# A change to a kernel

A Trainium2 kernel in raw Bass. Each change is traced through the code before it is run; then its result is given, and at the end why.

## The inputs

From the reference program:

~~~python
D_MODEL = 1024
BATCH = 1
SEQ = 512
DEPTH = 1
DEC_BATCH = 8
DEC_SEQ = 4
PAST_LEN = 2048
PAGE_SIZE = 128
HEAD_DIM = 64
D_ATT = D_MODEL
N_ATT_HEADS = D_ATT // HEAD_DIM
D_SSM = D_MODEL
N_SSM_HEADS = D_SSM // HEAD_DIM
N_SSM_GROUPS = 2
D_STATE = 128
CONV_WIDTH = 4
CONV_DIM = D_SSM + 2 * N_SSM_GROUPS * D_STATE
SSD_CHUNK = 128
D_MIX = D_ATT + D_SSM
DILATED_CONFIGS = ((128, 1), (512, 4), (2048, 16))
MAX_WINDOW = 2048
ATT_BLOCK = 128
PEER_HEADS = 8
PEER_NKEYS = 128
PEER_EXPERTS = PEER_NKEYS * PEER_NKEYS
PEER_TOPK = 16
PEER_DKEY = 256
PEER_BLOCK = 128
LN_EPS = 1e-5
RMS_EPS = 1e-5
ALPHA = (2 * DEPTH) ** 0.25
BETA = (8 * DEPTH) ** -0.25
Q_OFF = 0
K_OFF = D_ATT
V_OFF = 2 * D_ATT
Z_OFF = 3 * D_ATT
XBC_OFF = Z_OFF + D_SSM
DT_OFF = XBC_OFF + CONV_DIM
N_IN = DT_OFF + N_SSM_HEADS
kernel_name = 'hybrid_ssd_dilated_peer_step'
~~~

The reference program's inputs, by name, type and shape:

~~~text
x_prompt: float32 [1, 512, 1024]
x_sample: float32 [8, 4, 1024]
cache_k: float32 [1, 8, 2048, 16, 64]
cache_v: float32 [1, 8, 2048, 16, 64]
state_conv: float32 [1, 8, 3, 1536]
state_ssm: float32 [1, 8, 16, 64, 128]
w_in: float32 [1, 1024, 5648]
conv_w: float32 [1, 1536, 4]
conv_b: float32 [1, 1536]
dt_bias: float32 [1, 16]
a_log: float32 [1, 16]
d_skip: float32 [1, 16]
ssm_norm_g: float32 [1, 1024]
w_out: float32 [1, 2048, 1024]
ln1_g: float32 [1, 1024]
ln1_b: float32 [1, 1024]
peer_wq: float32 [1, 1024, 2048]
peer_keys: float32 [1, 2, 128, 128]
peer_u: float32 [1, 16384, 1024]
peer_v: float32 [1, 16384, 1024]
ln2_g: float32 [1, 1024]
ln2_b: float32 [1, 1024]
~~~

## The kernel

This version passes the check below. Parts that the changes do not touch are left out, as marked.

~~~python
import math
from contextlib import ExitStack
import numpy as np
import concourse.bass as bass
from concourse import mybir
F32 = mybir.dt.float32
U32 = mybir.dt.uint32
F32R = mybir.dt.float32r
I32 = mybir.dt.int32
ALU = mybir.AluOpType
ACT = mybir.ActivationFunctionType
AX = mybir.AxisListType
P = 128
# ... lines 14 to 20 left out
TILES = QT + 1
# ... lines 22 to 32 left out
PH, PK, TOPK = 8, 128, 16
# ... lines 34 to 38 left out
GRP = 4
# ... lines 40 to 53 left out
def constants():
# ... lines 55 to 64 left out
    cols = {
# ... lines 66 to 70 left out
        "iota": np.broadcast_to(np.arange(P, dtype=np.float32), (P, P)),
# ... lines 72 to 74 left out
    at, parts = {}, []
    n = 0
    for name, a in cols.items():
        at[name] = (n, a.shape[1])
        parts.append(a)
        n += a.shape[1]
    return at, np.ascontiguousarray(np.concatenate(parts, 1).astype(np.float32)), prompt_bias, np.ascontiguousarray(sample_bias)
CONST_AT, CONST_TABLE, PROMPT_BIAS, SAMPLE_BIAS = constants()
CONST_W = CONST_TABLE.shape[1]
class Steps:
    def __init__(self, sem):
        self.sem, self.base, self.n = sem, 0, 0
    def __call__(self, instruction):
        instruction.then_inc(self.sem, 1)
        self.n += 1
        return self.base + self.n
    def wait(self, eng):
        eng.wait_ge(self.sem, self.base + self.n)
    def enter(self, i, per):
        self.outer, self.per = self.base + self.n, per
        self.base, self.n = self.outer + i * per, 0
    def leave(self, count):
        assert self.n == self.per, (self.n, self.per)
        self.base, self.n = self.outer + count * self.per, 0
def layer(nc, t):
    ctx = ExitStack()
    with ctx:
        def sem(name):
            return ctx.enter_context(nc.semaphore(name))
        KW = 256
        overlays = []
        def overlay(at, *dims, kind=F32):
            n = len(overlays)
            with nc.sbuf_tensor(f"under{n}", [P, int(at * KW)], F32):
                with nc.sbuf_tensor(f"overlay{n}", [P, int(np.prod(dims))], kind) as tensor:
                    overlays.append((tensor, dims))
            return shaped(tensor[:, :], dims)
# ... lines 112 to 119 left out
        def cut(at, *dims):
            n = int(np.prod(dims))
            assert at * KW + n <= 206 * KW, (at, dims)
            return shaped(arena[:, int(at * KW):int(at * KW) + n], dims)
# ... lines 124 to 128 left out
        def const(name):
            at, w = CONST_AT[name]
            return consts[:, at:at + w]
        ident, ones = const("ident"), const("ones")
        small = lambda at, *dims: cut(6.25 + at / KW, *dims)
# ... lines 134 to 142 left out
        xraw = overlay(44, DC, TOK)
        dtw_raw, oldconv = overlay(62, DC, H), cut(64, XF, NB * 3)
        dtw = overlay(62.5, DC, H, kind=F32R), overlay(63, DC, H, kind=F32R)
        ratio, ratio_r = cut(66, TILES, H), cut(66.5, TILES, H)
        xs = overlay(84, DC, TPAD, kind=F32R), overlay(104, DC, TPAD, kind=F32R)
        nothing = overlay(67, TPAD - TOK)
        wraw, ws = overlay(153, 4, DC, P), (overlay(169, 4, DC, P, kind=F32R), overlay(185, 4, DC, P, kind=F32R))
# ... lines 150 to 171 left out
        bank = ctx.enter_context(nc.psum_tensor("bank", [P, 8, 512], F32))
# ... lines 173 to 182 left out
        dve_chain = Steps(sem("dve_chain"))
        act_chain = Steps(sem("act_chain"))
# ... lines 185 to 196 left out
        def copy_cache(sp, side, x):
            src, dst = (("cache_k", "o_ks"), ("cache_vall", "o_vsall"))[side]
            cutout = lambda ap, lo: ap.rearrange("b s d -> b (s d)")[:, bass.ds(x * CHUNK + lo, CHUNK)]\
# ... lines 200 to 204 left out
        def sp_project(sp):
# ... lines 206 to 210 left out
            with sp.Fori(0, BLOCKS // 4) as x:
                for s in range(4):
                    sp.wait_ge(w_lo, x * 4 + (s + 1))
                    sp.dma_start(wraw[:, s], t["w_in"][bass.ds(x * 4 + s, 1)].rearrange("s p c f -> p (s c) f"))\
# ... lines 215 to 242 left out
        def pool_project(pool):
# ... lines 244 to 250 left out
            with pool.Fori(0, BLOCKS // 4) as x:
                for s in range(4):
                    pool.wait_ge(w_hi, x * 4 + (s + 1))
                    pool.tensor_tensor(ws[1][:, s], wraw[:, s], ws[0][:, s].bitcast(F32), ALU.subtract).then_inc(w_lo, 1)
        def dve_split_x(dve):
            for c in range(DC):
                dve.wait_ge(x_hi, c + 1)
                dve.tensor_tensor(xs[1][:, c, 0:TOK], xraw[:, c], xs[0][:, c, 0:TOK].bitcast(F32), ALU.subtract).then_inc(x_lo, 1)
            dve.wait_ge(x_hi, DC + 1)
            dve.tensor_tensor(dtw[1], dtw_raw, dtw[0].bitcast(F32), ALU.subtract).then_inc(x_lo, 1)
# ... lines 261 to 290 left out
        def dve_project(dve):
# ... lines 292 to 295 left out
            with dve.Fori(0, XF // 4) as x:
                for s in range(4):
                    keep(x * 4 + s, s, xbc[:, bass.ds(x * 4 + s, 1), 3:3 + TOK])
# ... lines 299 to 301 left out
            with dve.Fori(0, 4) as x:
                dve_chain.enter(x, 3 * 2 * CW)
                for s in range(4):
                    keep(x * 4 + (XF + s), s, qk[:, bass.ds(x * 4 + s, 1)])
# ... lines 306 to 308 left out
            with dve.Fori(0, VG // 2) as x:
                for n in range(2 * TILES):
                    s, i = n // TILES, n % TILES
                    dve.wait_ge(rows_ready, x * 10 + (n + 1))
                    dve.tensor_copy(vz[0:rows(i), i, bass.ds(x * 512 + s * 256, 256)], bank[0:rows(i), 4 + n % 2, 0:2 * P]).then_inc(rows_kept, 1)
        after = {}
        def dve_dt(dve):
# ... lines 316 to 323 left out
            after["abs"] = step(dve.scalar_tensor_tensor(tmpa, dt, -1.0, dt, ALU.mult, ALU.max))
# ... lines 325 to 327 left out
            after["ratio"] = step(dve.tensor_scalar(ratio, tmpb, 1.0, 1e-30, ALU.subtract, ALU.max))
# ... lines 329 to 331 left out
            step(dve.tensor_tensor(tmpa, tmpa, ratio_r, ALU.mult))
            step.wait(dve)
            dve.wait_ge(dt_made, 3)
            step(dve.tensor_tensor(tmpb, tmpb, tmpa, ALU.mult))
# ... lines 336 to 338 left out
            after["dA"] = step(dve.scalar_tensor_tensor(
                dA, dt, -1.0, negA.unsqueeze(1).to_broadcast([P, TILES, H]), ALU.mult, ALU.mult))
# ... lines 341 to 354 left out
        def convolve(dve, f, n):
# ... lines 356 to 358 left out
            o = bass.ds(f, 1)
            out = ctmp[:, n % 2]
            outs = out[:, SEQ:].rearrange("p (b w) -> p b w", w=NT)
            for k in range(CW):
# ... lines 363 to 365 left out
                if k == 0:
                    step(dve.tensor_scalar(out[:, 0:SEQ], a, w, convb[:, o], ALU.mult, ALU.add))
                    step(dve.tensor_scalar(outs, b, w, convb[:, o], ALU.mult, ALU.add))
                else:
                    dve.wait_ge(step.sem, step.base + (step.n - 1))
                    step(dve.scalar_tensor_tensor(out[:, 0:SEQ], a, w, out[:, 0:SEQ], ALU.mult, ALU.add))
                    dve.wait_ge(step.sem, step.base + (step.n - 1))
                    step(dve.scalar_tensor_tensor(outs, b, w, outs, ALU.mult, ALU.add))
        def silu(act, f):
# ... lines 375 to 377 left out
            act.activation(xc[:, bass.ds(f, 1)].rearrange("p o n -> p (o n)"), ctmp[:, n], ACT.Silu).then_inc(silu_done, 1)
# ... lines 379 to 394 left out
        def sp_bias(sp):
# ... lines 396 to 398 left out
            with sp.Fori(1, H // 2) as k:
                for s in range(2):
                    sp.wait_ge(s_free, k * 8 + (4 * s - 4 + 2))
                    sp.dma_start(bst[:, s], t["prompt_bias"][bass.ds(k * 2 + s, 1)].rearrange("h p n -> p (h n)"))\
                        .then_inc(bias_in[s], 16)
                copy_cache(sp, 1, k - 1)
        def pool_stage(pool):
            pool.wait_ge(rows_ready, VG * TILES)
            def pair(p, s):
                for dst, lo in ((qst, 0), (kst, 8)):
                    pool.tensor_copy(dst[:, s], qk[:, bass.ds(p + lo, 1), 0:SEQ].rearrange("p o n -> p (o n)")).then_inc(staged, 1)
# ... lines 410 to 416 left out
        def pe_attend(pe):
# ... lines 418 to 435 left out
            def values(n, s, r, i, u):
                pe.wait_ge(pt_kept, u + 3)
                pe.wait_ge(att_kept, u + 1)
                for kt in range(i + 1):
                    mm = pe.matmul(bank[:, 4 + n % 2, 0:E], ptst[:, n % 2, kt * P:(kt + 1) * P],
                                   vz[:, kt, bass.ds(pp * (4 * E) + (2 * s + r) * E, E)], start=(kt == 0), stop=(kt == i))
# ... lines 442 to 459 left out
        def dve_attend(dve):
            dve.sem_inc(s_free, 2)
            dve.sem_inc(att_kept, 2)
            def bias(n, s, r, i, u):
# ... lines 464 to 468 left out
                dve.scalar_tensor_tensor(sst[:, n % 2, 0:k], bank[:, n % 2, 0:k], E ** -0.5, bst[:, r, SEQ - k:SEQ],
                                         ALU.mult, ALU.add).then_inc(s_free, 1)
                dve.wait_ge(s_free, u + 3)
                dve.tensor_reduce(nmax[:, n % 4:n % 4 + 1], sst[:, n % 2, 0:k], AX.X, ALU.max, negate=True).then_inc(max_ready, 1)
            def norm(n, s, r, i, u):
# ... lines 474 to 477 left out
                dve.tensor_scalar(att[:, i, bass.ds(pp * (4 * E) + (2 * s + r) * E, E)], bank[:, 4 + n % 2, 0:E],
                                  rden[:, n % 4:n % 4 + 1], None, ALU.mult).then_inc(att_kept, 1)
# ... lines 480 to 527 left out
        def sp_samples(sp):
            sp.wait_ge(rows_kept, VG * TILES + 2)
            sp.dma_start(sbias[0:ROWS], t["sample_bias"]).then_inc(sbias_in, 16)
            def keys_of(b0, first):
                for c in range(0, DC, 2):
# ... lines 533 to 535 left out
                    sp.dma_start(kring[:, 2 * s:2 * s + 2, 0:KEYS], t["cache_kT"][bass.ds(b0, 1), c:c + 2].rearrange("b c p n -> p (b c) n"))\
# ... lines 537 to 549 left out
        def dve_samples(dve):
# ... lines 551 to 555 left out
            def place_q(s, b):
                dve.wait_ge(k_used, b * DC + DC)
                for r in range(2):
                    dst = qflat[s].rearrange("p (c w) -> p c w", w=72)
                    dve.tensor_copy(dst[E * r:E * r + E, :, NT * r:NT * r + NT],
                                    qk[E * r:E * r + E, 0:DC, bass.ds(b * NT + SEQ, NT)]).then_inc(qd_ready, 1)
            def soft(b):
                dve.wait_ge(k_used, b * DC + 3 * DC)
                dve.wait_ge(d_exp, b + 1)
                dve_chain(dve.scalar_tensor_tensor(sdec[0:ROWS, 0:KEYS].rearrange("p (h n) -> p h n", h=2), bank[0:ROWS, 0:2, 0:KH],
                                                   E ** -0.5, sbias[0:ROWS, 0:KEYS].rearrange("p (h n) -> p h n", h=2), ALU.mult, ALU.add))
                dve.scalar_tensor_tensor(sdec[0:ROWS, KEYS:KALL], bank[0:ROWS, 2, 0:NT], E ** -0.5, sbias[0:ROWS, KEYS:KALL],
                                         ALU.mult, ALU.add).then_inc(d_biased, 1)
# ... lines 569 to 573 left out
                dve.tensor_scalar(pdec[0:ROWS, :], pdec[0:ROWS, :], rden[0:ROWS, 0:1], None, ALU.mult).then_inc(d_scaled, 1)
# ... lines 575 to 578 left out
            def keep(b):
                dve.wait_ge(d_back, b + 2)
                for r in range(2):
                    src = bank[:, 3, 0:DC * TW].rearrange("p (c w) -> p c w", w=TW)
                    dve.tensor_copy(mixT[E * r:E * r + E, 0:DC, bass.ds(b * NT + SEQ, NT)],
# ... lines 584 to 604 left out
        def act_samples(act):
# ... lines 606 to 618 left out
            def values_of(b0, first):
                for n, (lo, hi, dst) in enumerate(((0, 3, vring[:, 0:3]), (3, 6, vring[:, 3:6]), (6, 7, vring2))):
                    if not first:
                        act.wait_ge(v_used, b0 * KB + (hi - KB))
                    act.dma_start(dst, t["cache_v"][bass.ds(b0, 1), lo:hi].rearrange("b k p n -> p (b k) n")).then_inc(v_in[n], 16)
                if not first:
                    act.wait_ge(d_pv, b0 + 1)
                act.dma_start(vnew[0:NT], t["o_vs"][bass.ds(b0 * NT, NT)]).then_inc(vnew_in, 16)
# ... lines 627 to 638 left out
        def pe_samples(pe):
# ... lines 640 to 643 left out
            def scores(b, s):
                pe.wait_ge(qd_ready, b * 2 + 2)
                pe.wait_ge(d_biased, b + 1)
                for c in range(DC):
# ... lines 648 to 650 left out
                    pe.matmul(bank[0:ROWS, 2, 0:NT], lhsT, qk[:, DC + c, bass.ds(b * NT + SEQ, NT)], start=(c == 0), stop=(c == DC - 1))
                    pe.matmul(bank[0:ROWS, 0, 0:KH], lhsT, kring[:, c % 4, 0:KH], start=(c == 0), stop=(c == DC - 1))
                    pe.matmul(bank[0:ROWS, 1, 0:KH], lhsT, kring[:, c % 4, KH:KEYS], start=(c == 0), stop=(c == DC - 1)).then_inc(k_used, 1)
            def tail(b, s):
# ... lines 655 to 662 left out
                for kb in range(KB + 1):
# ... lines 664 to 667 left out
                    for half in range(2):
                        m, n = slice(half * HR, (half + 1) * HR), slice(half * 512, (half + 1) * 512)
# ... lines 670 to 708 left out
            def wait(self, eng, i, name):
                eng.wait_ge(self.sem, self.counts[i, name])
# ... lines 711 to 761 left out
        def pool_ssd_run(pool):
# ... lines 763 to 765 left out
            for i in range(TILES):
                r, sfx = rows(i), "" if i < QT else "_s"
                if i == QT:
                    pool_ssd.count_done(i, "dam", pool.tensor_tensor(
                        dAm[0:r].rearrange("p (b h) -> p b h", h=H), dA[0:r, i].unsqueeze(1).to_broadcast([r, NB, H]),
                        const("seqrow")[0:r].unsqueeze(2).to_broadcast([r, NB, H]), ALU.mult))
                    for g in range(GR):
                        pool_ssd.count_done(i, f"cmask{g}", pool.tensor_tensor(
                            cm[:, g], xc[:, 10 + g, SEQ:].unsqueeze(1).to_broadcast([P, NB, NS]),
                            const("seqcol").rearrange("p (b n) -> p b n", n=NS), ALU.mult))
                for q in heads4:
# ... lines 777 to 780 left out
                    pool_ssd.count_done(i, f"X{q}", pool.tensor_tensor(
                        xsb[0:r, q % 2, :, 0:r], const("tri" + sfx)[0:r, 0:r].unsqueeze(1).to_broadcast([r, 4, r]),
                        dA[0:r, i, 4 * q:4 * q + 4].unsqueeze(2).to_broadcast([r, 4, r]), ALU.mult))
        def pe_ssd_run(pe):
            pe.wait_ge(d_out, 3 + 2 * NB)
            pe.wait_ge(silu_done, XF + 1)
            for i in range(TILES):
                r, sfx, c0 = rows(i), "" if i < QT else "_s", i * P
                def seg(q):
# ... lines 790 to 794 left out
                    pe.matmul(o, const("ntri" + sfx)[0:r, 0:r], dA[0:r, i, 4 * q:4 * q + 4].unsqueeze(2).to_broadcast([r, 4, r]),
                              start=False, stop=False)
                    pe_ssd.count_done(i, f"seg{q}", pe.matmul(o, ident[0:r, 0:r],
                                  const("hide" + sfx)[0:r, 0:r].unsqueeze(1).to_broadcast([r, 4, r]), start=False, stop=True))
# ... lines 799 to 821 left out
                pe.matmul(bank[0:r, 3, 0:H], const("tri" + sfx)[0:r, 0:r], dA[0:r, i], start=True, stop=True)
                end = ones if i < QT else const("same_s")
# ... lines 824 to 916 left out
        def dve_ssd_run(dve):
            dve.wait_ge(normg_in, 16)
            dve.wait_ge(consts_in, 96)
            for i in range(TILES):
# ... lines 921 to 927 left out
                dve_ssd.count_done(i, "wdiff", dve.tensor_tensor(wsum[0:r], bank[0:r, 3, H:2 * H], tmpa[0:r, 0], ALU.subtract))
                act_ssd.wait(dve, i, "x_kept")
                dve_ssd.count_done(i, "xdt", dve.tensor_tensor(by_head(xdt, r), by_head(xtok, r), per_head(dt[0:r, i], r), ALU.mult))
                act_ssd.wait(dve, i, "wexp")
                dve_ssd.wait(dve, i, "xdt")
                dve_ssd.count_done(i, "xw", dve.tensor_tensor(by_head(xw, r), by_head(xdt, r), per_head(wend[0:r], r), ALU.mult))
                if i == QT:
                    dve_ssd.count_done(i, "bmask", dve.tensor_tensor(
                        bm[0:r], btok[0:r].rearrange("p g n -> p (g n)").unsqueeze(1).to_broadcast([r, NB, GR * N]),
                        const("seqrow")[0:r].unsqueeze(2).to_broadcast([r, NB, GR * N]), ALU.mult))
                act_ssd.wait(dve, i, "cb_kept")
                for q in heads4:
# ... lines 940 to 944 left out
                    dve_ssd.count_done(i, f"M{q}", dve.tensor_tensor(
                        msb[0:r, q % 2, :, 0:r], esb[0:r, q % 2, :, 0:r], cbs[0:r, q // 2, 0:r].unsqueeze(1).to_broadcast([r, 4, r]), ALU.mult))
                if i < QT:
# ... lines 948 to 952 left out
                    dve_ssd.count_done(i, "hd", dve.tensor_tensor(by_head(hT[:, (i + 1) % 2], P), by_head(hT[:, i % 2], P), per_head(etot, P), ALU.mult))
# ... lines 954 to 956 left out
                else:
                    for b in seqs:
# ... lines 959 to 961 left out
                        dve_ssd.count_done(i, f"hd{b}", dve.tensor_tensor(by_head(hn[:, b % 2], P), by_head(h0[:, b % 2], P),
                                                                      per_head(decs[:, b * H:(b + 1) * H], P), ALU.mult))
# ... lines 964 to 969 left out
                dve_ssd.count_done(i, "t_inter", dve.tensor_tensor(by_head(yb, r), two_banks(0, r), per_head(eacs[0:r], r), ALU.mult))
# ... lines 971 to 975 left out
                dve_ssd.count_done(i, "xD", dve.tensor_tensor(by_head(yu, r), by_head(xtok, r), per_head(dskip[0:r], r), ALU.mult))
# ... lines 977 to 980 left out
                dve_ssd.count_done(i, "u", dve.tensor_tensor(yb[0:r], yb[0:r], zs[0:r], ALU.mult))
                act_ssd.wait(dve, i, "sq1")
                dve_ssd.count_done(i, "var", dve.tensor_scalar(rstd[0:r], ssq[0:r], 1.0 / 512, EPS, ALU.mult, ALU.add))
# ... lines 984 to 988 left out
                for g in range(GR):
                    c = slice(g * 512, (g + 1) * 512)
                    dve_ssd.count_done(i, f"n{g}", dve.scalar_tensor_tensor(yo[0:r, c], yb[0:r, c], rstd[0:r, g:g + 1], normg[0:r, c], ALU.mult, ALU.mult))
# ... lines 992 to 995 left out
        h1, h1T = cut(186, TILES, D), overlay(169, DC, TOK)
# ... lines 997 to 1000 left out
        mixed, ln_step, ln_root = sem("mixed"), Steps(sem("ln_step")), sem("ln_root")
        h_turned, h_keptT = sem("h_turned"), sem("h_keptT")
        lnm = {}
        def layer_norm(dve, n, i, dst, g, b, product, loaded):
            r, s, step = rows(i), n % 2, ln_step
            x, residual = hpre[0:r, s], loaded()
            step(dve.scalar_tensor_tensor(x.rearrange("p (b n) -> p b n", b=2), residual.rearrange("p (b n) -> p b n", b=2), ALPHA,
                                          product, ALU.mult, ALU.add))
# ... lines 1009 to 1020 left out
            step(dve.tensor_scalar(x, x, mv[0:r, s, 0:1], mv[0:r, s, 1:2], ALU.subtract, ALU.mult))
            step.wait(dve)
            step(dve.tensor_tensor(x, x, g[0:r], ALU.mult))
# ... lines 1024 to 1085 left out
        def sp_query(sp):
# ... lines 1087 to 1090 left out
            with sp.Fori(1, QF // 4) as k:
                for s in range(4):
                    sp.wait_ge(q_ready, k * 4 + (s - 3))
                    sp.dma_start(wq[:, s], t["peer_wq"][bass.ds(k * 4 + s, 1)].rearrange("f p c n -> p (f c) n")).then_inc(wq_in[s], 16)
# ... lines 1095 to 1131 left out
        def dve_query(dve):
            dve.sem_inc(s_kept, 4)
            dve.wait_ge(sall_zeroed, 1)
            with dve.Fori(0, QF // 4) as k:
                for s in range(4):
                    f = k * 4 + s
                    dve.wait_ge(s_ready, f + 3)
                    dve.tensor_copy(sall[:, 0:QT, bass.ds(f, 1)].rearrange("p i o n -> p i (o n)"),
                                    bank[:, 4 + 2 * (s % 2), :].rearrange("p (i n) -> p i n", n=P)).then_inc(s_kept, 1)
                    dve.tensor_copy(sall[0:NS, QT, bass.ds(f, 1)].rearrange("p o n -> p (o n)"), bank[0:NS, 5 + 2 * (s % 2), 0:P]).then_inc(s_kept, 1)
# ... lines 1142 to 1145 left out
        cand = cut(86, PH, TOPK, TOPK)
        cv, cu, ca = cut(94, PH, TOPK), cut(94.5, PH, TOPK).bitcast(U32), cut(95, PH, TOPK).bitcast(U32)
        caf = cut(95.5, 2, PH, TOPK)
        cb_ = cut(96.5, PH, TOPK).bitcast(U32)
        hot = cut(97, PH, TOPK, TOPK)
        chosen = cut(105, 3, PH * TOPK)
        hsum, hrec = cut(106.5, PH), cut(106.6, PH)
        slotT = cut(161.5, 3, TILES * P)
        TOP = 12 * QF // 2
        picked, gate_exp, ch_turned, ch_kept = sem("picked"), sem("gate_exp"), sem("ch_turned"), sem("ch_kept")
        topk = Steps(sem("topk"))
        PER_TILE = 1 + 5 * QF + 2 + 5 * PH + 5 + 2 * 3 + 3
        cv2 = cut(107, PH, TOPK)
        def dve_topk(dve):
            step = topk
            dve.wait_ge(s_kept, 2 * QF + 4)
            NEGBIG = -3.0e38
            fences = []
            with dve.Fori(0, TILES) as i:
                step.enter(i, PER_TILE)
                step(dve.tensor_copy(sc, sall[:, bass.ds(i, 1)].rearrange("p o f n -> p (o f) n")))
                step.wait(dve)
                def fence():
                    step.wait(dve)
                    fences.append(0)
                    dve.memset(small(900 + len(fences), 1), 0.0)
                def top16(values, width, out_v, out_i, n):
                    for k in range(2):
                        fence()
                        for f in range(n):
                            step(dve.max(out_v(f, k), values(f)))
                        fence()
                        for f in range(n):
                            step(dve.max_index(out_i(f, k), out_v(f, k), values(f)))
                        if k == 0:
                            fence()
                            for f in range(n):
                                step(dve.match_replace(values(f), out_v(f, k), values(f), NEGBIG))
                top16(lambda f: sc[:, f], PK, lambda f, k: sv[:, f, K8 * k:K8 * k + K8], lambda f, k: su[:, f, K8 * k:K8 * k + K8], QF)
                step.wait(dve)
                step(dve.tensor_copy(si, su))
                v = sv.rearrange("p (h s) k -> p h s k", s=2)
                step(dve.tensor_tensor(cand, v[:, :, 0].unsqueeze(3).to_broadcast([P, PH, TOPK, TOPK]),
                                       v[:, :, 1].unsqueeze(2).to_broadcast([P, PH, TOPK, TOPK]), ALU.add))
                step.wait(dve)
                flat = cand.rearrange("p h a b -> p h (a b)")
                top16(lambda f: flat[:, f], TOPK * TOPK, lambda f, k: cv[:, f, K8 * k:K8 * k + K8],
                      lambda f, k: cu[:, f, K8 * k:K8 * k + K8], PH)
                step.wait(dve)
                step(dve.tensor_scalar(ca, cu, 4, None, ALU.logical_shift_right))
                step(dve.tensor_scalar(cb_, cu, 15, None, ALU.bitwise_and))
                step.wait(dve)
                step(dve.tensor_copy(caf[:, 0], ca))
                step(dve.tensor_copy(caf[:, 1], cb_))
                step(dve.tensor_tensor(cv2, cv, cv[:, :, 0:1].to_broadcast([P, PH, TOPK]), ALU.subtract))
                after["shifted"] = step.outer + step.n
                step.wait(dve)
                dve.wait_ge(ch_turned, i + 1)
                iv = si.rearrange("p (h s) k -> p h s k", s=2)
                for side in range(2):
                    step(dve.tensor_tensor(hot, caf[:, side].unsqueeze(3).to_broadcast([P, PH, TOPK, TOPK]),
                                           const("iota")[:, 0:TOPK].unsqueeze(1).unsqueeze(1).to_broadcast([P, PH, TOPK, TOPK]), ALU.is_equal))
                    step.wait(dve)
                    step(dve.tensor_tensor(hot, hot, iv[:, :, side].unsqueeze(2).to_broadcast([P, PH, TOPK, TOPK]), ALU.mult))
                    step.wait(dve)
                    step(dve.tensor_reduce(chosen[:, side].rearrange("p (h k) -> p h k", k=TOPK), hot, AX.X, ALU.add))
                    step.wait(dve)
                dve.wait_ge(gate_exp, i + 1)
                step(dve.tensor_reduce(hsum, cv2, AX.X, ALU.add))
                step.wait(dve)
                step(dve.reciprocal(hrec, hsum))
                step.wait(dve)
                step(dve.tensor_tensor(chosen[:, 2].rearrange("p (h k) -> p h k", k=TOPK), cv2,
                                       hrec.unsqueeze(2).to_broadcast([P, PH, TOPK]), ALU.mult))
                step.wait(dve)
            step.leave(TILES)
        AHEAD = 12
        EARLY, SLABS = AHEAD * TILES, TOK // SLAB
        assert EARLY + SLABS * GRP == PK
        slab = [cut(10, PK, SLAB), cut(26, PK, SLAB)]
# ... lines 1226 to 1232 stand in the diff
        hot_ready, g_done, g_kept = (sem(n) for n in ("hot_ready", "g_done", "g_kept"))
        slab_stored = [sem(f"slab_stored{s}") for s in range(2)]
        GS = SLAB // 4
        GROUPS = PK // GRP
        def sp_up(sp):
            for s in range(4):
                sp.sem_inc(a_stored[s], 16)
            for s in range(2):
                sp.sem_inc(slab_stored[s], 16)
            def fetch(a, s, first=False):
                if first:
                    sp.wait_ge(q_ready, QF)
                else:
                    sp.wait_ge(u_lo, a - 3)
                sp.dma_start(uraw[:, s], t["peer_u"][bass.ds(a, 1)].rearrange("a p c n -> p (a c) n")).then_inc(u_in[s], 16)
            def keep(a, s, g):
                sp.wait_ge(gelu_done, a + 3)
                sp.dma_start(t["act"][bass.ds(g, 1), :, s].rearrange("g p n -> p (g n)"), aring[:, s]).then_inc(a_stored[s], 16)
            for s in range(4):
                fetch(s, s, True)
            with sp.Fori(0, EARLY // 4) as x:
                for s in range(4):
                    fetch(x * 4 + (s + 4), s)
                    keep(x * 4 + s, s, x)
            def keep_slab(n, s):
                sp.wait_ge(g_kept, n * GS + (GS + 2))
                sp.dma_start(t["gate"][bass.ds(n, 1)].rearrange("s p a n -> p (s a) n"), slab[s]).then_inc(slab_stored[s], 16)
            def last_rows(n, more=True):
                for s in range(4):
                    if more:
                        fetch(n * 4 + (EARLY + s + 4), s)
                    keep(n * 4 + (EARLY + s), s, n + EARLY // 4)
            last_rows(0)
            sp_first_group(sp)
            with sp.Fori(0, (SLABS - 3) // 2) as x:
                for s in range(2):
                    keep_slab(x * 2 + s, s)
                    last_rows(x * 2 + (s + 1))
            for n in range(SLABS - 3, SLABS):
                keep_slab(n, n % 2)
                if n < SLABS - 1:
                    last_rows(n + 1, n + 1 < SLABS - 1)
        def act_up(act):
            act.wait_ge(h_keptT, 2 * TILES)
            act.wait_ge(s_ready, QF + 2)
            for c in range(DC):
                act.copy(hh[0][:, c], h1T[:, c]).then_inc(h_hi, 1)
            act.sem_inc(ch_kept, 1)
            act.sem_inc(gelu_done, 2)
            act.sem_inc(g_kept, 2)
            def hi(a, s, q):
                act.wait_ge(u_in[s], q * 16 + 16)
                act.copy(us[0][:, s], uraw[:, s]).then_inc(u_hi, 1)
            def gelu(a, s, q):
                act.wait_ge(u_done, a + 1)
                act.wait_ge(a_stored[s], q * 16 + 16)
                act.activation(aring[:, s].rearrange("p (h n) -> p h n", h=2), bank[:, 2 * (s % 2):2 * (s % 2) + 2, 0:HALF],
                               ACT.Gelu).then_inc(gelu_done, 1)
            for s in range(4):
                hi(s, s, 0)
            with act.Fori(0, TILES) as i:
                for n in range(AHEAD):
                    a, q = i * AHEAD + n, i * (AHEAD // 4) + n // 4
                    gelu(a, n % 4, q)
                    hi(a + 4, n % 4, q + 1)
                    if n == AHEAD - 3:
                        act.wait_ge(topk.sem, i * PER_TILE + after["shifted"])
                        act.activation(cv2, cv2, ACT.Exp).then_inc(gate_exp, 1)
                act.wait_ge(ch_turned, i + 2)
                act.copy(slotT[:, :, bass.ds(i * P, P)], bank[:, 6, 0:3 * P].rearrange("p (j n) -> p j n", j=3)).then_inc(ch_kept, 1)
            def last_rows(n, sl, more=True):
                for s in range(4):
                    a, q = n * 4 + (EARLY + s), n + EARLY // 4
                    gelu(a, s, q)
                    if more:
                        hi(a + 4, s, q + 1)
                    for par in range(2):
                        act.wait_ge(g_done, n * GS + (2 * s + par + 3))
                        act.copy(slab[sl][:, :, 8 * s + 4 * par:8 * s + 4 * par + 4].rearrange("p a n -> p n a"),
                                 bank[:, 4 + par, :].rearrange("p (n a) -> p n a", a=P)).then_inc(g_kept, 1)
            with act.Fori(0, (SLABS - 1) // 2) as x:
                for sl in range(2):
                    act.wait_ge(slab_stored[sl], x * 16 + 16)
                    last_rows(x * 2 + sl, sl)
            act.wait_ge(slab_stored[(SLABS - 1) % 2], 16 * (SLABS // 2 + 1))
            last_rows(SLABS - 1, (SLABS - 1) % 2, False)
        def pool_up(pool):
            pool.sem_inc(v_lo, 4)
            for c in range(DC):
                pool.wait_ge(h_hi, c + 1)
                pool.tensor_tensor(hh[1][:, c], h1T[:, c], hh[0][:, c].bitcast(F32), ALU.subtract).then_inc(h_lo, 1)
            pool.wait_ge(h_lo, DC)
            with pool.Fori(0, PK // 4) as x:
                for s in range(4):
                    pool.wait_ge(u_hi, x * 4 + (s + 1))
                    pool.tensor_tensor(us[1][:, s], uraw[:, s], us[0][:, s].bitcast(F32), ALU.subtract).then_inc(u_lo, 1)
        def pe_up(pe):
            pe.sem_inc(ch_turned, 1)
            pe.sem_inc(g_done, 2)
            pe.wait_ge(q_kept, QF + 2)
            pe.wait_ge(s_kept, 2 * QF + 4)
            pe.wait_ge(h_lo, DC)
            def up(a, s):
                pe.wait_ge(u_lo, a + 1)
                pe.wait_ge(gelu_done, a + 1)
                for half in range(2):
                    for c in range(DC):
                        mm = product(pe, bank[:, 2 * (s % 2) + half, 0:HALF], [w[:, s, c] for w in us],
                                     [h[:, c, half * HALF:(half + 1) * HALF] for h in hh], c == 0, c == DC - 1)
                mm.then_inc(u_done, 1)
            with pe.Fori(0, TILES) as i:
                for n in range(AHEAD):
                    up(i * AHEAD + n, n % 4)
                pe.wait_ge(topk.sem, i * PER_TILE + PER_TILE)
                pe.wait_ge(ch_kept, i + 1)
                for j in range(3):
                    mm = pe.transpose(bank[:, 6, j * P:(j + 1) * P], chosen[:, j], ident)
                mm.then_inc(ch_turned, 1)
            pe.wait_ge(ch_kept, TILES + 1)
            with pe.Fori(0, SLABS) as n:
                for s in range(4):
                    up(n * 4 + (EARLY + s), s)
                    for par in range(2):
                        w = n * GS + (2 * s + par)
# ... lines 1357 to 1375 stand in the diff
        agrp = [cut(at, GRP, TOK) for at in (99, 61)]
        ggrp = [cut(at, GRP * TOK) for at in (107.5, 69.5)]
        vraw, vs = overlay(83, 4, D), (overlay(116, 8, D, kind=F32R), overlay(148, 8, D, kind=F32R))
        prod = overlay(180, 2, TOK)
        a_in, gate_in = [sem(f"a_in{s}") for s in range(2)], [sem(f"gate_in{s}") for s in range(2)]
        vraw_in = [sem(f"vraw_in{s}") for s in range(4)]
        v_hi, v_lo, ga_hi, ga_lo, weighted, vp_done, added, acc_zeroed = (
            sem(n) for n in ("v_hi", "v_lo", "ga_hi", "ga_lo", "weighted", "vp_done", "added", "acc_zeroed"))
        def sp_rows(sp, x, par, k):
            a = x * 8 + (par * GRP + k)
            sp.wait_ge(v_lo, a + 1)
            sp.dma_start(vraw[:, k], t["peer_v"][bass.ds(a, 1)].rearrange("a p n -> p (a n)")).then_inc(vraw_in[k], 16)
        def sp_gelus(sp, x, par):
            g = x * 2 + par
            sp.wait_ge(weighted, g * GRP + 4)
            sp.dma_start(agrp[par], t["act"][bass.ds(g, 1)].rearrange("g p k n -> p (g k) n")).then_inc(a_in[par], 16)
        def sp_gates(sp, x, par):
            g = x * 2 + par
            sp.dma_start(ggrp[par].rearrange("p (s a n) -> p s (a n)", a=GRP, n=SLAB),
                         t["gate"].rearrange("s p a n -> p s (a n)")[:, :, bass.ds(g * (GRP * SLAB), GRP * SLAB)])\
                .then_inc(gate_in[par], 16)
        def sp_first_group(sp):
            sp.wait_ge(ch_kept, TILES + 1)
            for s in range(4):
                sp.wait_ge(a_stored[s], 32)
            sp_gelus(sp, 0, 0)
            for k in range(GRP):
                sp_rows(sp, 0, 0, k)
        def sp_values(sp):
            for s in range(2):
                sp.wait_ge(slab_stored[s], 16 * (1 + (SLABS + 1 - s) // 2))
            sp_gates(sp, 0, 0)
            for s in range(4):
                sp.wait_ge(a_stored[s], 16 * (GROUPS + 1))
            def group(x, par):
                sp_gelus(sp, x, par)
                sp_gates(sp, x, par)
                for k in range(GRP):
                    sp_rows(sp, x, par, k)
            group(0, 1)
            with sp.Fori(1, GROUPS // 2) as x:
                for par in range(2):
                    group(x, par)
            sp.wait_ge(copied, 16 * 32)
        def pool_values_lo(pool):
            pool.wait_ge(u_done, PK)
            with pool.Fori(0, PK // 8) as x:
                for j in range(8):
                    pool.wait_ge(v_hi, x * 8 + (j + 1))
                    pool.tensor_tensor(vs[1][:, j], vraw[:, j % GRP], vs[0][:, j].bitcast(F32), ALU.subtract).then_inc(v_lo, 1)
        def act_values(act):
            with act.Fori(0, GROUPS // 2) as x:
                for j in range(8):
                    par, k = j // GRP, j % GRP
                    if k == 0:
                        act.wait_ge(vp_done, x * (2 * DC) + (par * DC + DC))
                    act.wait_ge(vraw_in[k], x * 32 + (16 * par + 16))
                    act.copy(vs[0][:, j], vraw[:, k]).then_inc(v_hi, 1)
                    act.wait_ge(weighted, x * 8 + (j + 9))
                    act.copy(ga[0][:, j], prod[:, j % 2]).then_inc(ga_hi, 1)
        def pe_values(pe):
            pe.sem_inc(vp_done, 2 * DC)
            pe.wait_ge(gelu_done, PK + 2)
            pe.wait_ge(g_kept, SLABS * GS + 2)
            with pe.Fori(0, GROUPS // 2) as x:
                for par in range(2):
                    g = x * 2 + par
                    pe.wait_ge(ga_lo, g * GRP + (GRP + 2))
                    pe.wait_ge(v_lo, g * GRP + (GRP + 4))
                    for c in range(DC):
                        pe.wait_ge(added, g * DC + (c + 5))
                        for half in range(2):
                            for k in range(GRP):
                                j = par * GRP + k
                                mm = product(pe, bank[:, 2 * (c % 4) + half, 0:HALF], [v[:, j, c * P:(c + 1) * P] for v in vs],
                                             [w[:, j, half * HALF:(half + 1) * HALF] for w in ga], k == 0, k == GRP - 1)
                        mm.then_inc(vp_done, 1)
        def dve_values(dve):
            dve.sem_inc(added, 8)
            dve.sem_inc(ga_lo, 2)
# ... lines 1456 to 1460 left out
            def weigh(g2, par, g):
                def times(k):
                    if k == 0:
                        dve.wait_ge(a_in[par], g2 * 16 + 16)
                        dve.wait_ge(gate_in[par], g2 * 16 + 16)
                    dve.wait_ge(ga_lo, g * GRP + (k + 1))
                    dve.tensor_tensor(prod[:, k % 2].rearrange("p (s n) -> p s n", n=SLAB),
                                      agrp[par][:, k].rearrange("p (s n) -> p s n", n=SLAB),
                                      ggrp[par].rearrange("p (s a n) -> p s a n", a=GRP, n=SLAB)[:, :, k], ALU.mult).then_inc(weighted, 1)
                def low(k):
                    dve.wait_ge(ga_hi, g * GRP + (k + 1))
                    j = par * GRP + k
                    dve.tensor_tensor(ga[1][:, j], prod[:, k % 2], ga[0][:, j].bitcast(F32), ALU.subtract).then_inc(ga_lo, 1)
# ... lines 1474 to 1478 left out
            def add(g2, par, g):
# ... lines 1480 to 1624 left out
def kernel(**inputs):
# ... lines 1626 to 1629 left out
    t = {k: nc.dram_tensor(k, v.shape, F32, kind="ExternalInput").ap() for k, v in ins.items()}
    t.update({k: nc.dram_tensor(k, s, F32, kind="ExternalOutput").ap() for k, s in OUTS.items()})
    t["gate"] = nc.dram_tensor("gate", (TOK // SLAB, P, PK, SLAB), F32, kind="Internal").ap()
    t["act"] = nc.dram_tensor("act", (PK // GRP, P, GRP, TOK), F32, kind="Internal").ap()
# ... lines 1634 to 1646 left out
~~~

## The check

Each version is built for the chip and then run in the instruction-level simulator with its race detector on. The run must end, and the outputs must be finite and agree with the reference within bounds. A version can fail by a data race, a semaphore race, a deadlock, NaN or inf, wrong values, a read of memory that it has not written, or a refusal by the build. The simulator fills memory that was never written with NaN and refuses most reads of bytes that still belong to an earlier tile.

## Change 1, to the kernel above

~~~diff
--- before.py
+++ after.py
@@ -1226,7 +1226,9 @@
         hh = overlay(108, DC, TOK, kind=F32R), overlay(125, DC, TOK, kind=F32R)
         uraw, us = overlay(142, 4, DC, P), (overlay(50, 4, DC, P, kind=F32R), overlay(169, 4, DC, P, kind=F32R))
         aring = cut(66, 4, TOK)
-        hot_a, hot_b = cut(75, 2, 4, P), cut(79, 2, 4, P)
+        hot_a, hot_b = overlay(75, 2, 4 * P, kind=F32R), [overlay(at, 2, 4 * P, kind=F32R) for at in (79, 42)]
+        gate_hi, gate_lo = overlay(46, TILES * P, kind=F32R), cut(158, TILES * P)
+        gates_split = Steps(sem("gates_split"))
         h_hi, h_lo = sem("h_hi"), sem("h_lo")
         u_in, a_stored = [sem(f"u_in{s}") for s in range(4)], [sem(f"a_stored{s}") for s in range(4)]
         u_hi, u_lo, u_done, gelu_done = (sem(n) for n in ("u_hi", "u_lo", "u_done", "gelu_done"))
@@ -1357,19 +1359,30 @@
                         pe.wait_ge(hot_ready, w + 1)
                         pe.wait_ge(g_kept, w + 1)
                         for j in range(4):
-                            mm = pe.matmul(bank[:, 4 + par, j * P:(j + 1) * P], hot_b[:, par, j], hot_a[:, par, j], start=True, stop=True)
+                            to = slice(j * P, (j + 1) * P)
+                            for part in range(2):
+                                mm = pe.matmul(bank[:, 4 + par, to], hot_b[part][:, par, to], hot_a[:, par, to], start=(part == 0), stop=(part == 1))
                         mm.then_inc(g_done, 1)
         def dve_onehots(dve):
             dve.sem_inc(weighted, 8)
             dve.wait_ge(ch_kept, TILES + 1)
+            gates_split(dve.tensor_copy(gate_hi, slotT[:, 2]))
+            gates_split.wait(dve)
+            gates_split(dve.tensor_tensor(gate_lo, slotT[:, 2], gate_hi.bitcast(F32), ALU.subtract))
+            gates_split.wait(dve)
+            gates_split(dve.tensor_copy(slotT[:, 2], gate_hi.bitcast(F32)))
+            gates_split.wait(dve)
             with dve.Fori(0, TOK // 8) as x:
                 for par in range(2):
                     w = x * 2 + par
                     dve.wait_ge(g_done, w + 1)
                     for j in range(4):
                         at = lambda row: slotT[:, row, bass.ds(w * 4 + j, 1)]
-                        dve.tensor_scalar(hot_a[:, par, j], const("iota"), at(0), None, ALU.is_equal)
-                        last = dve.tensor_scalar(hot_b[:, par, j], const("iota"), at(1), at(2), ALU.is_equal, ALU.mult)
+                        to = slice(j * P, (j + 1) * P)
+                        dve.tensor_scalar(hot_a[:, par, to], const("iota"), at(0), None, ALU.is_equal)
+                        for hot, part in zip(hot_b, (slotT[:, 2], gate_lo)):
+                            last = dve.tensor_scalar(hot[:, par, to], const("iota"), at(1), part[:, bass.ds(w * 4 + j, 1)],
+                                                     ALU.is_equal, ALU.mult)
                     last.then_inc(hot_ready, 1)
         acc = cut(10, DC, TOK)
         ga = overlay(27, 8, TOK, kind=F32R), overlay(44, 8, TOK, kind=F32R)
~~~

### Trace

1. The hunks in order.
 - Hunk 1: `hot_a` becomes an F32R overlay at 75. `hot_b` becomes two F32R overlays at 79 and 42. `gate_hi` is an F32R overlay at 46, `gate_lo` an F32 cut at 158, and `gates_split` a new semaphore counter.
 - Hunk 2, PE: each one-hot product becomes two matmuls into the same 128 columns of bank 4 + par, with start on part 0 and stop on part 1.
 - Hunk 2, DVE: three instructions split `slotT[:, 2]` into a high and a low part. The loop body grows from 8 to 12 `tensor_scalar` per trip of `w`.

2. Sizes. `KW = 256` floats, so offsets are in KiB. `EARLY + SLABS * GRP == PK` with EARLY = 12·5 = 60 gives SLABS = 17, so SLAB = 32 and TOK = 544. `hot_a` is 2·512 floats = 4 KiB: 75 to 79. `hot_b` takes 79 to 83 and 42 to 46. `gate_hi` is 640 floats = 2.5 KiB: 46 to 48.5. `gate_lo` takes 158 to 160.5.

3. Do the new ranges meet a buffer of the same phase? `slab` is 128·32 floats = 16 KiB each: 10 to 26 and 26 to 42, ending exactly where `hot_b[1]` starts. `us[0]` is 50 to 66, `aring` 66 to 74.5, `hh` 108 to 142, `uraw` 142 to 158, `slotT` 161.5 to 169, `us[1]` 169 to 185. `hot_b[1]` and `gate_hi` lie in the gap 42 to 50, and `gate_lo` in the gap 158 to 161.5. None of the printed buffers of this phase overlaps them.

4. Does an earlier owner still live there? The lines that place `sall`, `sc`, `sv`, `su` and `si` are left out. `sall` is 5·16·128 floats = 40 KiB by its use, and it may well reach 42 to 50. Its last reader is `step(dve.tensor_copy(sc, sall[...]))` in the top-k loop, followed by `step.wait(dve)`. The onehots wait for `ch_kept, TILES + 1`. That count is 1 from `act.sem_inc(ch_kept, 1)` plus five slot copies. The fifth copy needs PE's last transposes, and PE waited for `topk.sem` at `i * PER_TILE + PER_TILE`. All top-k work therefore precedes the first write to `gate_hi`. Query-phase scores are also behind `s_kept`. No printed line leaves a live reader in either gap.

5. Do later buffers overwrite too early? `ga[0]` is 8·544 floats = 17 KiB: 27 to 44, and it meets `hot_b[1]` at 42 to 44. `ga[1]`, 44 to 61, meets the rest of it and `gate_hi`. ACT writes `ga[0]` only after `act.wait_ge(weighted, x * 8 + (j + 9))`: the first wait is 9, and `sem_inc(weighted, 8)` gives 8, so one DVE `prod` must have been counted.
 That places ACT after the DVE writes, but PE's reads need another edge. ACT's last slab wait is `g_done, n * GS + (2 * s + par + 3)` = 16·8 + 10 = 138. Initial 2 plus 136 groups is 138, so ACT has seen every group finish, provided `act_values` follows `act_up` on ACT, whose call lines are left out. DVE's `low` waits for `ga_hi`, which comes from that ACT copy, so `ga[1]` is ordered too.

6. `gate_lo` against `vs[1]`, 148 to 180: Pool writes it after `v_hi`, which ACT raises in `act_values`. By step 5 the last hot group, and with it the last read of `gate_lo`, is complete by then. `ggrp[1]`, 69.5 to 78, meets `hot_a`. Its load comes in `sp_values` after the final `slab_stored` waits, which rest on `g_kept` and hence `g_done`. Both close.

7. The split itself. Are all 640 columns of `slotT[:, 2]` written? For each i, `act.copy(slotT[:, :, bass.ds(i * P, P)], ...)` writes 128 columns, and five tiles give 640. For columns 544 to 639 the source is partitions 32 to 127 of `chosen`; top-k runs over all 128 partitions behind `sall_zeroed`. These columns have a writer. No read of unwritten bytes arises from the visible writers, and columns past 543 feed no hot trip: the last w is 135, j = 3, column 543.

8. DVE read-after-write in the split. The Trainium skill's VectorE page warns that the DRAIN does not make a same-engine read-after-write safe. `gates_split.wait(dve)` stands after every step, at values 1, 2 and 3. Step 2 reads `gate_hi` after wait 1. Step 3 overwrites `slotT[:, 2]` after wait 2, so step 2's read is over. The loop reads `slotT[:, 2]` and `gate_lo` after wait 3. The semaphore has one writer and no loop, so no count can be met by a different increment.

9. Loop handshakes. w = 0: DVE waits for `g_done` 1 against an initial 2, and writes slot 0. w = 2: it waits for 3, so group 0 is finished before slot 0 is rewritten. w = 135: it waits for 136, so 134 groups, 0 to 133, are finished and slot 1 is free. PE waits for `hot_ready, w + 1`. Only the twelfth instruction increments. Does it cover the other eleven? The skill calls VectorE a strict FIFO, and its DRAIN text says that the next op starts only when the pipe is empty, except where instructions are not held. The twelve write disjoint ranges through the same pipeline, and none reads another's result. The increment still sits on the last writer, `hot_b[1]` of j = 3, so no later write is left uncovered.

10. PSUM. For j = 0, part 0 starts: it clears the bank's bits and overwrites columns 0 to 127. Part 1 then finds the bits set and adds. j = 1 clears the whole bank's bits again, but the skill's PSUM page says that only bits are cleared, not data, and j = 0 is already complete. The groups run one after another, so no open sum is lost. ACT reads after `g_done`, which rides on the last part 1 of j = 3; the skill states that matmuls complete in program order. PE reuses a bank only at `g_kept, w + 1`, with initial 2.

11. Operands. Stationary and moving operands are both F32R `[128, 128]` and written through F32R views. The output is 128 fp32 columns of one bank. Both pointer scalars, `at(1)` and `part[...]`, are F32 `[P, 1]`, so they have the same dtype, as the skill requires of a pair. `slotT[:, 2]` has dims `[P, 640]`, so `part[:, bass.ds(...)]` is a column. In `dve_onehots` the name `hot` is local, so the top-k `hot` is untouched.

12. Values. `hot_a` is 0 or 1. `hot_b[0]` is 0 or `slotT[:, 2]`, now already rounded to F32R, so a second rounding loses nothing. `hot_b[1]` holds the remainder, rounded. Their two products sum to the gate to about the precision of a hi-lo pair. Did overwriting `slotT[:, 2]` hurt another reader? In the printed code only the onehots read it.

13. Weighing. No fault was reached. The riskiest new access is `hot_b[1]` at 42 to 46 with `gate_hi` behind it, lying over later `ga` and possibly over `sall`. The waits `ch_kept, TILES + 1` before and `g_done` 138 after close it. What remains open is the left-out placement of buffers near 42 to 50 and 158 to 161. The forecast is a pass.

Verdict before the run: it passes the check (chance of passing: 85 in 100).

### Result

The version passed the check.

## Why change 1 passed

A near version failed with a data race:

~~~text
RaceCondition: Single-core race (core 0)
WRITE(overlay22) without proper synchronization with prior op READ(overlay18) which is PE instruction #7272, but this WRITE is only synchronized with PE instructions through #7266. The current op is SDMA packets on HWDGE queue of SP (qSPDynamicHW) engines 0,1,2,3,4,5,6,7,8,9,10,11,12,13,14,15 (#321 on engine 0).
Prior Instruction I-7040 :  PE Matmult out=[dt.float32@bank_set+2304:[[4096, 128], [1, 128]]] in=[dt.float32r@overlay16_set+256:[[1024, 128], [1, 128]], dt.float32r@overlay18_set+256:[[1024, 128], [1, 128]]] start_tensor_calc=False stop_tensor_calc=True tile_size=(128, 128) tile_position=(0, 0) 
[cut]
~~~

From that version to this one:

~~~diff
--- before.py
+++ after.py
@@ -1227,7 +1227,6 @@
         uraw, us = overlay(142, 4, DC, P), (overlay(50, 4, DC, P, kind=F32R), overlay(169, 4, DC, P, kind=F32R))
         aring = cut(66, 4, TOK)
-        hot_a, hot_b = overlay(75, 2, 4 * P, kind=F32R), [overlay(at, 2, 4 * P, kind=F32R) for at in (79, 83)]
-        gate_hi, gate_lo = overlay(88, TILES * P, kind=F32R), cut(90.5, TILES * P)
-        gate_as = cut(93, TILES * P)
+        hot_a, hot_b = overlay(75, 2, 4 * P, kind=F32R), [overlay(at, 2, 4 * P, kind=F32R) for at in (79, 42)]
+        gate_hi, gate_lo = overlay(46, TILES * P, kind=F32R), cut(158, TILES * P)
         gates_split = Steps(sem("gates_split"))
         h_hi, h_lo = sem("h_hi"), sem("h_lo")
@@ -1370,6 +1369,7 @@
             gates_split(dve.tensor_copy(gate_hi, slotT[:, 2]))
             gates_split.wait(dve)
-            gates_split(dve.tensor_copy(gate_as, gate_hi.bitcast(F32)))
             gates_split(dve.tensor_tensor(gate_lo, slotT[:, 2], gate_hi.bitcast(F32), ALU.subtract))
+            gates_split.wait(dve)
+            gates_split(dve.tensor_copy(slotT[:, 2], gate_hi.bitcast(F32)))
             gates_split.wait(dve)
             with dve.Fori(0, TOK // 8) as x:
@@ -1381,5 +1381,5 @@
                         to = slice(j * P, (j + 1) * P)
                         dve.tensor_scalar(hot_a[:, par, to], const("iota"), at(0), None, ALU.is_equal)
-                        for hot, part in zip(hot_b, (gate_as, gate_lo)):
+                        for hot, part in zip(hot_b, (slotT[:, 2], gate_lo)):
                             last = dve.tensor_scalar(hot[:, par, to], const("iota"), at(1), part[:, bass.ds(w * 4 + j, 1)],
                                                      ALU.is_equal, ALU.mult)
~~~

The easiest way to break this was to put the new one-hot and gate buffers over memory that a later phase fills early. `vraw` is `overlay(83, 4, D)`: 4·1024 floats, 16 KiB, so 83 to 99. SP fills it from `sp_first_group`, which runs before the main slab loop. Its waits are `ch_kept`, `a_stored`, `weighted` and `v_lo`, and none of them is a wait on `g_done`. PE is therefore still reading one-hots when those DMAs land.

The near version had `for at in (79, 83)`, so `hot_b[1]` was 83 to 87, with `gate_hi`, `gate_lo` and `gate_as` at 88 to 95.5, all inside `vraw`. The message fits. Taking `hot_a` as overlay16, the order of the calls makes `hot_b[1]` overlay18 and `vraw` overlay22. The read is the second product (`start_tensor_calc=False`) in bank 4, columns 256 to 383. The write is an SP DMA.

The passing line is `for at in (79, 42)`, with `overlay(46, TILES * P, kind=F32R), cut(158, TILES * P)`. `hot_b[0]` ends at 83, where `vraw` begins. The later users of 42 to 48.5 and 158 to 160.5 are `ga` and `vs[1]`, written after `act_up` has waited for `g_done` 138. The deciding rule, that a write must be ordered after the read, comes from the message; the early load comes from the code.

On a chip. No chip run of this version is shown, and a pass in the simulator leaves that open.

The trace in hindsight. Steps 3, 5 and 6 decided it: the gaps 42 to 50 and 158 to 161.5 are clear, and `ga`, `vs[1]` and `ggrp[1]` come after the last group. There is an omission, though: no step mentions `vraw` at 83 to 99 or the early `sp_first_group` load, which is the danger the near run exposed. Step 13 therefore names a different closing line from the one that matters most, and `hot_b[0]` ending exactly at 83 was never checked. Step 4's placement of `sall` and step 5's order of `act_up` before `act_values` rest on left-out lines. The pass settles both for the simulator run, as it does the open placement doubt of step 13.

To carry over. When scratch buffers are placed in a shared arena, list every buffer of the next phase that a prefetch fills while the current phase still runs, and compare its byte range with the new ones. Here the prefetch was `sp_first_group` into `vraw`, and its waits did not cover the one-hot reads.
